# Split-precision (high and low F32R) cross-attention scores for the prompt tiles of the second layer's mixing phase

A Trainium2 kernel in raw Bass, reviewed for correctness before it was run.

## The reference

~~~python
import jax, jax.numpy as jnp
from jax import lax
import numpy as np
D_MODEL = 1024
BATCH = 1
SEQ = 2048
DEPTH = 2
DEC_BATCH = 8
DEC_SEQ = 16
PAST_LEN = 128
CHUNK = 64
N_PAST_CHUNKS = 8
PAST_BAND = N_PAST_CHUNKS * CHUNK
BAND = (N_PAST_CHUNKS + 1) * CHUNK
MIX_WIDTH = 3 * D_MODEL // 4
X_WIDTH = D_MODEL // 4
D_INNER = MIX_WIDTH + X_WIDTH
HD_A = 64
H_A = MIX_WIDTH // HD_A
REL_CLIP = 128
DK_B = 128
DV_B = 128
H_B = MIX_WIDTH // DK_B
H_X = 4
HD_X = X_WIDTH // H_X
N_MEM = 256
N_MIXERS = 2
N_A = (DEPTH + 1) // 2
N_B = DEPTH // 2
D_PROJ = 3 * MIX_WIDTH + X_WIDTH + D_INNER
EPS = 1e-6
NEG = -1e30
F32 = jnp.float32
kernel_name = 'hybrid_streaming_encoder_step'
def rmsnorm(x, g):
    x32 = x.astype(F32)
    y = x32 * lax.rsqrt(jnp.mean(x32 * x32, axis=-1, keepdims=True) + EPS)
    return (y * g.astype(F32)).astype(x.dtype)
def heads(t, h, d):
    return t.reshape(*t.shape[:-1], h, d)
def rel_bias_lookup(table, dist):
    idx = jnp.clip(dist, -REL_CLIP, REL_CLIP) + REL_CLIP
    return table[:, idx].astype(F32)
def band_attn_prompt(q, k, v, table):
    b, t = q.shape[:2]
    nc = t // CHUNK
    qc = q.reshape(b, nc, CHUNK, H_A, HD_A)
    pad = ((0, 0), (N_PAST_CHUNKS, 0), (0, 0), (0, 0), (0, 0))
    kp = jnp.pad(k.reshape(b, nc, CHUNK, H_A, HD_A), pad)
    vp = jnp.pad(v.reshape(b, nc, CHUNK, H_A, HD_A), pad)
    kb = jnp.concatenate([kp[:, j:j + nc] for j in range(N_PAST_CHUNKS + 1)], axis=2)
    vb = jnp.concatenate([vp[:, j:j + nc] for j in range(N_PAST_CHUNKS + 1)], axis=2)
    s = jnp.einsum('bcqhd,bckhd->bchqk', qc, kb).astype(F32) * (HD_A ** -0.5)
    dist = PAST_BAND + jnp.arange(CHUNK)[:, None] - jnp.arange(BAND)[None, :]
    s = s + rel_bias_lookup(table, dist)
    valid = (jnp.arange(BAND) // CHUNK)[None, :] >= (N_PAST_CHUNKS - jnp.arange(nc))[:, None]
    s = jnp.where(valid[None, :, None, None, :], s, NEG)
    p = jax.nn.softmax(s, axis=-1).astype(v.dtype)
    o = jnp.einsum('bchqk,bckhd->bcqhd', p, vb)
    return o.reshape(b, t, MIX_WIDTH)
def band_attn_sample(q, k, v, k_cache, v_cache, table):
    b, s_len = q.shape[:2]
    L = k_cache.shape[1]
    kk = jnp.concatenate([k_cache.astype(k.dtype), k], axis=1)
    vv = jnp.concatenate([v_cache.astype(v.dtype), v], axis=1)
    s = jnp.einsum('bqhd,bkhd->bhqk', q, kk).astype(F32) * (HD_A ** -0.5)
    dist = L + jnp.arange(s_len)[:, None] - jnp.arange(L + s_len)[None, :]
    s = s + rel_bias_lookup(table, dist)
    p = jax.nn.softmax(s, axis=-1).astype(v.dtype)
    o = jnp.einsum('bhqk,bkhd->bqhd', p, vv)
    return o.reshape(b, s_len, MIX_WIDTH)
def hgrn2_inputs(a, b, c, lb):
    q = heads(a, H_B, DK_B).astype(F32)
    z = heads(b, H_B, DK_B).astype(F32)
    i = heads(c, H_B, DV_B).astype(F32)
    lbh = lb.reshape(H_B, DK_B)
    log_f = jnp.logaddexp(jnp.log(lbh), jnp.log1p(-lbh) + jax.nn.log_sigmoid(z))
    k = (1.0 - lbh) * jax.nn.sigmoid(-z)
    return q, k, i, log_f
def hgrn2_block(S, q, k, i, log_f):
    t = q.shape[1]
    A = jnp.cumsum(log_f, axis=1)
    causal = jnp.tril(jnp.ones((t, t), dtype=bool))
    diff = A[:, :, None] - A[:, None, :]
    decay = jnp.exp(jnp.where(causal[None, :, :, None, None], diff, -jnp.inf))
    attn = jnp.einsum('bthk,btshk,bshk->bhts', q, decay, k)
    o = jnp.einsum('bhts,bshv->bthv', attn, i) + jnp.einsum('bthk,bhkv->bthv', q * jnp.exp(A), S)
    a_last = A[:, -1]
    S_new = jnp.exp(a_last)[..., None] * S + jnp.einsum('bshk,bshv->bhkv', k * jnp.exp(a_last[:, None] - A), i)
    return S_new, o
def hgrn2_prompt(q, k, i, log_f):
    b, t = q.shape[:2]
    nb = t // CHUNK
    def to_blocks(u):
        return u.reshape(b, nb, CHUNK, *u.shape[2:]).swapaxes(0, 1)
    S0 = jnp.zeros((b, H_B, DK_B, DV_B), F32)
    S, o = lax.scan(lambda S, xs: hgrn2_block(S, *xs), S0,
                    (to_blocks(q), to_blocks(k), to_blocks(i), to_blocks(log_f)))
    return S, o.swapaxes(0, 1).reshape(b, t, H_B, DV_B)
def hgrn2_out(o, g, dtype):
    o = rmsnorm(o, g.reshape(H_B, DV_B))
    return o.reshape(*o.shape[:-2], MIX_WIDTH).astype(dtype)
def mem_kv(mem, g, w):
    kv = rmsnorm(mem, g) @ w
    return heads(kv[..., :X_WIDTH], H_X, HD_X), heads(kv[..., X_WIDTH:], H_X, HD_X)
def cross_attn(q, mk, mv):
    s = jnp.einsum('bthd,bmhd->bhtm', q, mk.astype(q.dtype)).astype(F32) * (HD_X ** -0.5)
    p = jax.nn.softmax(s, axis=-1).astype(q.dtype)
    o = jnp.einsum('bhtm,bmhd->bthd', p, mv.astype(q.dtype))
    return o.reshape(*o.shape[:-2], X_WIDTH)
def in_proj(x, g, w):
    p = rmsnorm(x, g) @ w
    m = MIX_WIDTH
    return (p[..., :m], p[..., m:2 * m], p[..., 2 * m:3 * m],
            heads(p[..., 3 * m:3 * m + X_WIDTH], H_X, HD_X), p[..., 3 * m + X_WIDTH:])
def out_proj(x, mix_o, xq, mk, mv, gate, w):
    y = jnp.concatenate([mix_o, cross_attn(xq, mk, mv)], axis=-1) * jax.nn.silu(gate)
    return x + y @ w
def setup_inputs(seed: int = 0) -> dict:
    key = jax.random.key(seed)
    ks = jax.random.split(key, 18)
    band_len = min(PAST_BAND, PAST_LEN)
    def nrm(k, shape, s=1.0):
        return s * jax.random.normal(k, shape, F32)
    return {
        'x_prompt': nrm(ks[0], (BATCH, SEQ, D_MODEL)),
        'x_sample': nrm(ks[1], (DEC_BATCH, DEC_SEQ, D_MODEL)),
        'cache_a_k': nrm(ks[2], (N_A, DEC_BATCH, band_len, H_A, HD_A)),
        'cache_a_v': nrm(ks[3], (N_A, DEC_BATCH, band_len, H_A, HD_A)),
        'state_b': nrm(ks[4], (N_B, DEC_BATCH, H_B, DK_B, DV_B), 0.3),
        'cache_mem_k': nrm(ks[5], (DEPTH, DEC_BATCH, N_MEM, H_X, HD_X)),
        'cache_mem_v': nrm(ks[6], (DEPTH, DEC_BATCH, N_MEM, H_X, HD_X)),
        'mem_prompt': nrm(ks[7], (BATCH, N_MEM, D_MODEL)),
        'ln_g': 1.0 + nrm(ks[8], (DEPTH, D_MODEL), 0.02),
        'w_in': nrm(ks[9], (DEPTH, D_MODEL, D_PROJ), D_MODEL ** -0.5),
        'w_out': nrm(ks[10], (DEPTH, D_INNER, D_MODEL), D_INNER ** -0.5),
        'rel_bias_table': nrm(ks[11], (N_A, H_A, 2 * REL_CLIP + 1), 0.5),
        'lower_bounds': nrm(ks[12], (N_B, MIX_WIDTH)),
        'hgrn_norm_g': 1.0 + nrm(ks[13], (N_B, MIX_WIDTH), 0.02),
        'mem_norm_g': 1.0 + nrm(ks[14], (DEPTH, D_MODEL), 0.02),
        'w_mem_kv': nrm(ks[15], (DEPTH, D_MODEL, 2 * X_WIDTH), D_MODEL ** -0.5),
        'final_g': 1.0 + nrm(ks[16], (D_MODEL,), 0.02),
    }
def reference(x_prompt, x_sample, cache_a_k, cache_a_v, state_b, cache_mem_k, cache_mem_v, mem_prompt,
              ln_g, w_in, w_out, rel_bias_table, lower_bounds, hgrn_norm_g, mem_norm_g, w_mem_kv, final_g):
    lb_all = jnp.cumsum(jax.nn.softmax(lower_bounds.astype(F32), axis=0), axis=0)
    lb_all = lb_all - lb_all[:1]
    xp, xs = x_prompt, x_sample
    ak_p, av_p, sb_p, mk_pl, mv_pl, ak_s, av_s, sb_s = [], [], [], [], [], [], [], []
    for l in range(DEPTH):
        j = l // N_MIXERS
        mk_p, mv_p = mem_kv(mem_prompt, mem_norm_g[l], w_mem_kv[l])
        a_p, b_p, c_p, xq_p, g_p = in_proj(xp, ln_g[l], w_in[l])
        a_s, b_s, c_s, xq_s, g_s = in_proj(xs, ln_g[l], w_in[l])
        if l % N_MIXERS == 0:
            k_p, v_p = heads(b_p, H_A, HD_A), heads(c_p, H_A, HD_A)
            o_p = band_attn_prompt(heads(a_p, H_A, HD_A), k_p, v_p, rel_bias_table[j])
            k_s, v_s = heads(b_s, H_A, HD_A), heads(c_s, H_A, HD_A)
            o_s = band_attn_sample(heads(a_s, H_A, HD_A), k_s, v_s, cache_a_k[j], cache_a_v[j], rel_bias_table[j])
            keep = min(PAST_BAND, k_p.shape[1])
            ak_p.append(k_p[:, -keep:])
            av_p.append(v_p[:, -keep:])
            ak_s.append(k_s)
            av_s.append(v_s)
        else:
            S_p, o = hgrn2_prompt(*hgrn2_inputs(a_p, b_p, c_p, lb_all[j]))
            o_p = hgrn2_out(o, hgrn_norm_g[j], xp.dtype)
            S_s, o = hgrn2_block(state_b[j].astype(F32), *hgrn2_inputs(a_s, b_s, c_s, lb_all[j]))
            o_s = hgrn2_out(o, hgrn_norm_g[j], xs.dtype)
            sb_p.append(S_p.astype(xp.dtype))
            sb_s.append(S_s.astype(state_b.dtype))
        xp = out_proj(xp, o_p, xq_p, mk_p, mv_p, g_p, w_out[l])
        xs = out_proj(xs, o_s, xq_s, cache_mem_k[l], cache_mem_v[l], g_s, w_out[l])
        mk_pl.append(mk_p)
        mv_pl.append(mv_p)
    y_prompt = rmsnorm(xp, final_g)
    y_sample = rmsnorm(xs, final_g)
    return (y_prompt, y_sample, jnp.stack(ak_p), jnp.stack(av_p), jnp.stack(sb_p), jnp.stack(mk_pl), jnp.stack(mv_pl),
            jnp.stack(ak_s), jnp.stack(av_s), jnp.stack(sb_s))
_drawn_inputs = setup_inputs
def setup_inputs(seed=0):
    import zlib
    import numpy as np
    out = dict(_drawn_inputs(seed))
    spreads = {}
    factors = {'hgrn_norm_g': 6.024, 'mem_norm_g': 2.773, 'final_g': 2.858}
    for name, (base, spread) in spreads.items():
        noise = np.random.default_rng([zlib.crc32(name.encode()), seed]).standard_normal(out[name].shape)
        drawn = base * np.exp(spread * noise) if base else spread * noise
        out[name] = __import__('jax').numpy.asarray(drawn.astype(out[name].dtype))
    for name, factor in factors.items():
        out[name] = (out[name] * factor).astype(out[name].dtype)
    return out
~~~

## The kernel before

This version passed the check below.

Parts that the change does not touch are left out, as marked.

~~~python
from contextlib import ExitStack
import concourse.bass as bass
from concourse import mybir
F32 = mybir.dt.float32
F32R = mybir.dt.float32r
U32 = mybir.dt.uint32
ALU = mybir.AluOpType
ACT = mybir.ActivationFunctionType
AX_X = mybir.AxisListType.X
P = 128
D = 1024
KD = D // P
SEQ = 2048
NT = SEQ // P
TS = NT
NTOK = SEQ + P
SB, SL = 8, 16
MIX = 768
MG = MIX // P
HA, HD = 12, 64
HX = 4
NMEM = 256
XW = HX * HD
NG = (3 * MIX + XW + D) // P
CHUNK = 64
BAND = 640
CLIP = 128
EPS = 1e-6
DEPTH = 2
BIG = 1e30
GQ, GK, GV, GX, GG = 0, MG, 2 * MG, 3 * MG, 3 * MG + 2
HALF, SHALF = 2 * P, P // 2
PASSES, TERMS, WPAIRS = NT // 4, 7, NG // 2
STEPS = TERMS * WPAIRS
ORDER = [0, 1, 2] + list(range(GG // 2, NG // 2)) + list(range(3, GG // 2))
# ... lines 36 to 50 left out
BLOCKS = [(0, 512), (512, 512), (1024, 384), (1408, 384), (1792, 384)]
NBLK = len(BLOCKS)
# ... lines 53 to 70 left out
class Semaphores:
# ... lines 72 to 75 left out
    def __call__(self, name):
        self.held.append(self.ctx.enter_context(self.nc.semaphore(name)))
        return self.held[-1]
    def software(self, name):
        return self._software.enter_context(self.nc.semaphore(name))
# ... lines 81 to 112 left out
class Early:
    COUNT, TILES = 5, [TS, 0, 1, 2, 3]
# ... lines 115 to 144 left out
class Opening:
    RING = 5
    SWIDE = 2 * P + P
# ... lines 148 to 177 left out
    def load(self, sp, v, l, n):
        mk, mv = (v[name][l].rearrange("b (t p) h d -> p (b t) (h d)", p=P) for name in ("cache_mem_k", "cache_mem_v"))
        ak, av = (v[name][0].rearrange("b s h d -> s b (h d)") for name in ("cache_a_k", "cache_a_v"))
        def cols(g, count):
            return v["proj"][g:g + count, :, SEQ:NTOK].rearrange("g p n -> p g n")
        def part(src, g, i):
            return src[:, SB * i:SB * (i + 1), g * P:(g + 1) * P]
        for at, to, src, done in ((0, self.raw[0], part(mk, 0, 0), self.s_raw[0]), (1, self.raw[1], part(mk, 0, 1), self.s_raw[0]),
# ... lines 186 to 196 left out
class Sample:
    STEPS = 4
# ... lines 199 to 236 left out
    def carry(self, nc, act, i):
# ... lines 238 to 243 left out
        nc.scalar.copy(two(self.qm[2 * m], m)[:, :, 0], two(self.qm[m], m)[:, :, 0])
        nc.scalar.copy(two(self.km[2 * m], m)[:, :, 1], two(self.km[m], m)[:, :, 1]).then_inc(self.s_ca, 1)
class Halves:
    SLOTS = TERMS + 2
    SUMS = {0: ((0, 0), (1, 1), ALU.add), 2: ((1, 0), (0, 0), ALU.subtract), 4: ((0, 1), (1, 1), ALU.subtract),
            5: ((0, 0), (0, 1), ALU.add), 6: ((1, 0), (1, 1), ALU.add)}
    PLAIN = {1: (0, 0), 3: (1, 1)}
# ... lines 251 to 278 left out
    MADE = {0: {0: 1, 2: 2, 4: 3, 5: 4, 6: 5}, 1: {0: 1, 6: 2, 2: 3, 5: 4, 4: 5}}
# ... lines 280 to 287 left out
    def high(self, nc, act, p, j):
        if j in self.SUMS:
            act.wait_ge(self.s_add, 5 * p + self.MADE[min(p, 1)][j])
        nc.scalar.copy(self.of(self.hi, p, j), self.source(p, j)).then_inc(self.s_hi, 1)
    def low(self, nc, dve, p, j):
        dve.wait_ge(self.s_hi, TERMS * p + j + 1)
        nc.vector.tensor_tensor(self.of(self.lo, p, j), self.source(p, j), self.of(self.hi, p, j).bitcast(F32),
                                ALU.subtract).then_inc(self.s_lo, 1)
class Terms:
    SUMS = {0: ((0, 0), (1, 1), ALU.add), 1: ((1, 0), (1, 1), ALU.add), 3: ((0, 0), (0, 1), ALU.add),
            5: ((1, 0), (0, 0), ALU.subtract), 6: ((0, 1), (1, 1), ALU.subtract)}
    PLAIN = {2: (1, 1), 4: (0, 0)}
    ON_DVE, ON_POOL = (0, 1, 3), (5, 6)
# ... lines 301 to 378 left out
    def low(self, nc, dve, step):
# ... lines 380 to 383 left out
        nc.vector.scalar_tensor_tensor(out=self.lo[j][:], in0=self.source(step), scalar=scale_of(column(step // TERMS), self.l),
                                       in1=self.hi[j][:].bitcast(F32), op0=ALU.mult, op1=ALU.subtract).then_inc(self.s_lo, 1)
class Room:
    WIDE = 2 * (HALF + SHALF)
# ... lines 388 to 402 left out
def hybrid_encoder(nc, x_prompt, x_sample, cache_a_k, cache_a_v, state_b, cache_mem_k, cache_mem_v, mem_prompt,
# ... lines 404 to 407 left out
    with top, nc.allow_non_contiguous_dma(reason="channel vectors onto partitions, and the small bias table"):
        def dram(name, shape):
            return nc.dram_tensor(name, shape, F32, kind="Internal").ap()
        def sb_in(ctx):
            return lambda name, shape, dt=F32: ctx.enter_context(nc.sbuf_tensor(name, shape, dt))
        def sb_far_in(ctx):
            return lambda name, shape, dt=F32: ctx.enter_context(nc.sbuf_tensor(name, shape, dt, side="right"))
        def ps_in(ctx):
            return lambda name, shape, dt=F32: ctx.enter_context(nc.psum_tensor(name, shape, dt))
# ... lines 417 to 510 left out
def begin(nc, sem, sb_in, ps_in, v, x, w, x_of, keep):
# ... lines 512 to 514 left out
    RING, PIECES, PER = 5, 8, 2
    order = ["m0", "m1", TS, 0, 1, 2, 3]
    S_ALL = len(order)
    s_in = [sem(f"bg_in{i}") for i in range(S_ALL)]
    HELD = [0, 1, 2, 3, 0, 1, 0, 1]
# ... lines 520 to 531 left out
    LAST = S_ALL - 1
# ... lines 533 to 538 left out
    with ExitStack() as ctx:
# ... lines 540 to 548 left out
        TP = [[ps(f"bg_tp{i}{h}", [P, 512]) for h in range(2)] for i in range(2)]
        KV = [ps(f"bg_kv{i}", [P, 512]) for i in range(4)]
        with nc.Block() as block:
# ... lines 552 to 601 left out
            def _(act):
# ... lines 603 to 612 left out
                def values(l):
                    act.wait_ge(s_piece, PIECES // DEPTH * (l + 1))
                    for t in range(2):
                        nc.scalar.copy(kv[:, 2 * l + t], KV[2 * l + t][:]).then_inc(s_kvev, 1)
                def keys(l):
                    act.wait_ge(s_kt, l + 1)
# ... lines 619 to 659 left out
            def _(dve):
# ... lines 661 to 683 left out
                dve.wait_ge(s_gt, 1)
                nc.vector.tensor_tensor(lbd[:], lbraw[:], lbraw[:], ALU.subtract).then_inc(s_lbx, 1)
                for s in range(S_ALL):
                    if s + 2 < S_ALL:
# ... lines 688 to 778 left out
def project(nc, l, sem, ps_in, v, x, w, x_of, proj, keep, room, early, samp, opening):
    ident, g_ln, neg_half = v["ident"], v["g_ln"], v["neg_half"]
    ALL, TILES = PASSES * STEPS, 4 * (PASSES - 1)
# ... lines 782 to 788 left out
    TURNS = [(0, 0), (1, 0), (2, 0), (0, 1), (3, 1), (4, 1), (3, 0), (4, 0), (1, 1), (2, 1)]
    ON_ACT = [(2, 0), (4, 1), (4, 0), (2, 1)]
    LOWS = {5: 1, 6: 3, 8: 0, 10: 2, 12: 4, 13: 5, 14: 6}
    if l:
        x.evacuated = 8
    RAWS, TURNED = x.evacuated, len(TURNS) * l
# ... lines 795 to 802 left out
    COUNT = {plain: 0, gate: 1, forget: 2}
# ... lines 804 to 815 left out
    NOUT, LATER = (3, 13) if l else (2, 11)
    def stored(q):
        return 16 * sum(1 + 2 * (i < WPAIRS) for i in range(q % NOUT, q + 1, NOUT))
    with ExitStack() as ctx:
# ... lines 820 to 834 left out
        TP = ps(f"pj{l}_tp", [P, 512])
        SPACE = [B76[:, 0], B76[:, 1], B1[:], B52[:, 1], B4[:], B52[:, 0], TP[:], B3[:]]
        BANK = [B1[:], B52[:, 1], B4[:], B52[:, 0], B3[:], B76[:, 1], B76[:, 0]]
# ... lines 838 to 856 left out
        with nc.Block() as block:
# ... lines 858 to 975 left out
            def _(act):
                def copy(step):
                    q, j = divmod(step, TERMS)
                    n = x.width(q // WPAIRS)
                    act.wait_ge(s_mm, step + 1)
                    if j == 0:
                        if q >= NOUT:
                            act.wait_ge(s_st[q % NOUT], stored(q - NOUT))
                        nc.scalar.copy(halves(q, 0, 0, "both"), twice(BANK[0][:, 0:n], n)).then_inc(s_cp, 1)
                    else:
                        row, h = (1, 0) if j == 1 else (0, 1)
                        nc.scalar.copy(half(q, row, h), BANK[j][:, 0:n]).then_inc(s_cp, 1)
                def sigmoid(q, row):
                    cols, sig = row_of(q, row), sig_of(q)
# ... lines 990 to 1247 left out
class Next:
    MASKED, BLK = 6, P // 4
    ROWS, LATE_ROWS = (0, 1, 2, 3, 6, 7, 4, 5), (6, 7)
# ... lines 1251 to 1264 left out
    def load_queries(self, sp, proj, t):
        sp.dma_start(self.xq[:], self.cols(proj, GX, 2, t)).then_inc(self.s_ldq, 16)
    def load_tile(self, sp, proj, kgate, t):
        for buf, src in ((self.q, self.cols(proj, GQ, MG, t)), (self.f, self.cols(proj, GK, MG, t)), (self.k, self.cols(kgate, 0, MG, t))):
# ... lines 1269 to 1273 left out
def sample_mix(nc, sem, sb_in, sb_far_in, ps_in, v, o_s, woh, wol, wor, samp, ahead):
    ident, proj, seqmask, neg_half = v["ident"], v["proj"], v["seqmask"], v["neg_half"]
    l, LEVELS, QUADS, QR, H3 = 1, 5, 4, 32, MG // 2
    ROWS, PLAIN_ROWS = Next.ROWS, (4, 5)
# ... lines 1278 to 1287 left out
    with ExitStack() as ctx:
# ... lines 1289 to 1311 left out
        XA = ps("sm_X", [P, 4 * 512])
        X = [XA[:, 512 * i:512 * (i + 1)] for i in range(4)]
        TP = [ps(f"sm_TP{i}", [P, 512]) for i in range(2)]
        OB = ps("sm_OB", [P, 1024])
# ... lines 1316 to 1325 left out
        with nc.Block() as block:
# ... lines 1327 to 1348 left out
            def _(pool):
# ... lines 1350 to 1376 left out
                for r in PLAIN_ROWS:
                    pool.wait_ge(s_wh, r + 1)
                    nc.gpsimd.tensor_tensor(wol[:, ROWS[r]], wraw[r], woh[:, ROWS[r]].bitcast(F32), ALU.subtract).then_inc(s_wlp, 1)
                pool.wait_ge(s_ms, 1)
                nc.gpsimd.tensor_tensor(rs[:], ms[:], neg_half[:, 0:MG], ALU.pow).then_inc(s_rs, 1)
# ... lines 1382 to 1513 left out
            def _(dve):
# ... lines 1515 to 1550 left out
                def weights_low(r):
                    k = ROWS[r]
                    dve.wait_ge(s_wh, r + 1)
                    nc.vector.scalar_tensor_tensor(out=wol[:, k], in0=wraw[r], scalar=gain(k), in1=woh[:, k].bitcast(F32),
                                                   op0=ALU.mult, op1=ALU.subtract).then_inc(s_wl, 1)
                link(nc.vector.tensor_reduce(ind[:], seqmask[:].rearrange("p (b two) -> p two b", two=2), AX_X, ALU.add))
                link(nc.vector.tensor_scalar(par[:], ind[:], -BIG, BIG, ALU.mult, ALU.add))
# ... lines 1558 to 1594 left out
            def _(act):
                def keys_copy(b):
                    act.wait_ge(s_kt, b + 1)
                    nc.scalar.copy(kT[b // 4][:, :, 2 * P * (b % 4):2 * P * (b % 4 + 1)], TP[b % 2][:].rearrange("p (g n) -> p g n", g=2)).then_inc(s_ke, 1)
                def six_copy(dst, s_turned, s_done):
                    act.wait_ge(s_turned, 1)
                    for c in range(2):
                        nc.scalar.copy(dst[:, 384 * c:384 * c + 384], TP[c][:, 0:384]).then_inc(s_done, 1)
                def exp(u):
                    act.wait_ge(s_mn, u + 1)
                    nc.scalar.activation(se[u][:], se[u][:], ACT.Exp, bias=mn[:, u:u + 1], scale=-1.0,
                                         accum_out=tot[:, u:u + 1]).then_inc(s_exp, 1)
                def probs(u):
                    act.wait_ge(s_xt, u + 1)
                    nc.scalar.copy(pt[u][:], TP[u % 2][:]).then_inc(s_xp, 1)
                def decay(h):
                    act.wait_ge(s_o, h + 1)
# ... lines 1612 to 1649 left out
def prompt_band(nc, l, sem, sb_in, sb_far_in, ps_in, v, early, opening):
    ident, proj, mem_kT, mem_v, seqmask = (v[n] for n in ("ident", "proj", "mem_kT", "mem_v", "seqmask"))
    PAIRS, RING, LOW = KD, Opening.RING, 3
    TILES = NT + 1
    U_ALL = TILES * PAIRS
    XP, QUADS, QR = HX // 2, 4, 32
    SWIDE = Opening.SWIDE
    FIRST = (6, 0, 7, 1, 2, 3, 4, 5)
# ... lines 1658 to 1672 left out
    with ExitStack() as ctx:
# ... lines 1674 to 1707 left out
        SC, TP = [six[:, 0], six[:, 1]], six[:, 2]
        OB = ps("pb_OB", [P, 512])
        OP = ps("pb_OP", [P, 512])
# ... lines 1711 to 1714 left out
        KEYS = [own, late, [opening.k2], [own[0]], [late[0]], [vspare[:, 0]], [own[0]], [late[0]]]
        VALS = [[vspare[:, 0], vspare[:, 1]], [vspare[:, 2], kspare], [opening.v2], [own[1]], [late[1]], [vspare[:, 1]],
                [vspare[:, 2]], [own[1]]]
        TURN = [OP[:], SC[0][:, 512:1024], SC[1][:, 512:1024]]
# ... lines 1719 to 1755 left out
        FROM = [[0, 1536], [896, 2432]]
# ... lines 1757 to 1766 left out
        with nc.Block() as block:
            @block.sync
            def _(sp):
# ... lines 1770 to 1772 left out
                def load_queries(T):
                    sp.dma_start(q[T % 2][:], cols(GQ, MG, T)).then_inc(s_ldq[T % 2], 16)
                    sp.dma_start(xq[T % 2][:], cols(GX, 2, T)).then_inc(s_ldq[T % 2], 16)
                def load_keys(T):
                    slot = T % RING
# ... lines 1778 to 1787 left out
                def cached(bufs, src, g, s_in):
                    n = 2 * SB // len(bufs) if len(bufs) == 2 else SB
                    for i, buf in enumerate(bufs):
                        part = src[:, i * n:(i + 1) * n, g * P:(g + 1) * P]
                        if len(buf.shape) == 4:
                            part = part.rearrange("p (a b) n -> p a b n", a=2)
                            for a in range(2):
                                sp.dma_start(buf[:, a], part[:, a]).then_inc(s_in, 16)
                        else:
                            sp.dma_start(buf, part).then_inc(s_in, 16)
                mk, mv = (v[n][l].rearrange("b (t p) h d -> p (b t) (h d)", p=P) for n in ("cache_mem_k", "cache_mem_v"))
                ak, av = (v[n][0].rearrange("b s h d -> s b (h d)") for n in ("cache_a_k", "cache_a_v"))
# ... lines 1800 to 1803 left out
                def load_weights(k):
                    sp.dma_start(wraw[:, k], v["w_out"][l, k * P:(k + 1) * P]).then_inc(s_w[k], 16)
                def band_bias(part, s_in):
                    sp.dma_start(bias[:, :, part], bass.AP(v["ext"].tensor, P - 1 + part.start,
                                                           [[767, P], [P * 768, HA], [1, part.stop - part.start]])).then_inc(s_in, 16)
                def store_values(T):
                    sp.wait_ge(s_va, T + 1)
# ... lines 1811 to 1920 left out
            def _(pe):
# ... lines 1922 to 1932 left out
                def scores_sample(u, p):
# ... lines 1934 to 1949 left out
                    if p >= XP:
                        if p == XP:
                            pe.wait_ge(s_ldk[0], 16)
                        for h in range(2):
                            po = HD * h
                            nc.tensor.matmul(SC[h][:, 2 * P:3 * P], q[0][po:po + HD, p - XP], kring[po:po + HD, p - XP, 0:P],
                                             start=True, stop=True).then_inc(s_sc, 1)
                def scores(u):
                    T, p = step(u)
                    if p == 0:
                        pe.wait_ge(s_ldq[T % 2], 32 * (T // 2 + 1))
                        if T:
                            pe.wait_ge(s_ldk[T % 2], 16 * (T // 2 + 1))
# ... lines 1963 to 1973 left out
                    if is_cross(T, p):
                        for h in range(2):
                            po = HD * h
                            nc.tensor.matmul(scores_at(u, h, u % 2, NMEM // P), xq[T % 2][po:po + HD, p - MG],
                                             mem_kT[po:po + HD, l, p - MG], start=True, stop=True).then_inc(s_sc, 1)
                        return
                    n = tiles_of(T, p)
# ... lines 1981 to 2159 left out
            def _(dve):
# ... lines 2161 to 2227 left out
                def low_part(job, b):
                    dve.wait_ge(s_yh, 2 * job + b + 1)
                    nc.vector.tensor_tensor(y_of(yl, job, b), y_of(y, job, b),
                                            yh[job % 2][:, 4 * b:4 * b + 4].bitcast(F32).rearrange("p k n -> p (k n)"),
                                            ALU.subtract).then_inc(s_yl, 1)
                def add(job, half):
                    dve.wait_ge(s_op, 2 * job + half + 1)
# ... lines 2235 to 2311 left out
            def _(act):
# ... lines 2313 to 2322 left out
                def low(u, h):
                    T, p = step(u)
                    at = low_of(tiles_of(T, p)) * P
                    act.wait_ge(s_tp, 2 * u + h + 1)
                    nc.scalar.copy(pt[u % 2][h][:, 0:at], turned_to(u, h)[:, 0:at]).then_inc(s_eva, 1)
                def keys_low(p, r):
                    n = rounds_before(p) + r
# ... lines 2330 to 2336 left out
                def values_low(T):
                    act.wait_ge(s_tv, T + 1)
                    if T == RING:
                        act.wait_ge(s_vo, 16)
                    nc.scalar.copy(vring[:, T % RING, 0:384], (TP if T < 2 else SC[1])[:, 0:384]).then_inc(s_va, 1)
                def keys_out_low(n, dst):
                    act.wait_ge(s_tk, n + 1)
                    if n:
                        act.wait_ge(s_gr, U_ALL)
                    nc.scalar.copy(dst[:, 0:384], TP[:, 0:384]).then_inc(s_tka, 1)
                def weights_high(i):
                    k = FIRST[i]
                    act.wait_ge(s_w[k], 16)
                    nc.scalar.copy(woh[:, k], wraw[:, k]).then_inc(s_wh, 1)
                def y_high(job, b):
                    act.wait_ge(s_y, 2 * job + b + 1)
# ... lines 2353 to 2407 left out
def prompt_hgrn(nc, l, sem, sb_in, ps_in, v, o_s, woh, wol, wor, ahead):
    ident, proj, mem_kT, mem_v, neg_half = (v[n] for n in ("ident", "proj", "mem_kT", "mem_v", "neg_half"))
    LEVELS, MASKED, STEPS, CHUNKS, LATE, BLK = 8, Next.MASKED, 7, 2 * KD, 11, Next.BLK
    JOBS = NT + 1
# ... lines 2412 to 2420 left out
    s_hv, s_sq, s_ms, s_rs, s_o, s_ot, s_y, s_yh, s_yl = (
        sem(f"hg_{n}") for n in ("hv", "sq", "ms", "rs", "o", "ot", "y", "yh", "yl"))
    s_op, s_xadd, s_fsq, s_fms, s_frs, s_out = (sem(f"hg_{n}") for n in ("op", "xadd", "fsq", "fms", "frs", "out"))
    s_xs, s_mn, s_exp, s_inv, s_rb, s_xt, s_xa, s_xd, s_pv, s_gm = (
        sem(f"hg_{n}") for n in ("xs", "mn", "exp", "inv", "rb", "xt", "xa", "xd", "pv", "gm"))
    with ExitStack() as ctx:
        sb, ps = sb_in(ctx), ps_in(ctx)
        q, f, k, tT, gt, xq, masks = ahead.q, ahead.f, ahead.k, ahead.vT, ahead.gate, ahead.xq, ahead.own
        qm = {m: sb(f"hg_q{m}", [P, MIX]) for m in (1, 2, 4, 8, 16, 32, 64, 128)}
        km = {m: sb(f"hg_k{m}", [P, MIX]) for m in (2, 4, 8, 16, 32, 64, 128)}
        tm = {m: sb(f"hg_t{m}", [P, MIX // m]) for m in (2, 4, 8, 16, 32, 64, 128)}
        qm[0], km[0], km[1], tm[1] = q, k, k, f
        am = sb("hg_a", [P, MIX])
        near = sb("hg_near", [P, MG * BLK])
        inat = [sb(f"hg_inat{i}", [P, MIX]) for i in range(2)]
        knat = sb("hg_knat", [P, 2, 512])
        st = sb("hg_state", [P, MIX])
        xt = [sb(f"hg_x{i}", [P, D]) for i in range(2)]
        se = sb("hg_se", [P, HX * NMEM])
        pt = sb("hg_pt", [P, HX * NMEM])
        mn, tot, rs = (sb(f"hg_{n}", [P, HX]) for n in ("mn", "tot", "rs"))
        rb = sb("hg_rb", [P, HX, HD])
        o = sb("hg_o", [P, MIX])
        junk = sb("hg_junk", [P, D], mybir.dt.bfloat16)
        ssq, ms, rs6 = (sb(f"hg_{n}", [P, MG]) for n in ("ssq", "ms", "rs6"))
        fs, fm, fr = (sb(f"hg_{n}", [P, 2]) for n in ("fs", "fm", "fr"))
        y = [sb(f"hg_y{i}", [P, 512]) for i in range(2)]
        yh = sb("hg_yh", [P, KD, P], F32R)
        yl = sb("hg_yl", [P, KD, P], F32R)
        fg = sb("hg_fg", [P, D])
        SC = [ps(f"hg_SC{i}", [P, 512]) for i in range(3)]
        TP = ps("hg_TP", [P, 1024])
        OB = [ps(f"hg_OB{i}", [P, 512]) for i in range(2)]
        OP = ps("hg_OP", [P, 512])
        GROUPS = (0, 1, 2, 6, 3, 4, 5, 7)
        def heads_of(c):
            return [(h, slice(h * P, (h + 1) * P), slice((h - H3 * c) * P, (h - H3 * c + 1) * P)) for h in range(H3 * c, H3 * c + H3)]
        def three(a):
            return a.rearrange("p (h n) -> p h n", n=P)
        def two(a, width):
            return a[:].rearrange("p (n two m) -> p n two m", two=2, m=width)
        def tile_of(job):
            return TS if job == 0 else job - 1
        def order_of(t):
            kv = [("kv", 0), ("kv", 1)] if t else []
            return [0, 1, 2, ("x", 0), ("x", 1), 3] + kv + [4, 5, 6, 7]
        place_of = {}
        owner = []
        for t in range(NT + 1):
            for what in (order_of(t) if t < NT else [("kv", 0), ("kv", 1)]):
                place_of[t, what] = len(owner)
                owner.append((t, what))
        def bank(t, what):
            return place_of[t, what] % 3
        def sum_of(job, half):
            return SC[bank(NT - 1, LEVELS - 1)] if (job, half) == (JOBS - 1, 0) else OP
        def blocks(a):
            return a.rearrange("p (h n) -> p h n", n=BLK)
        with nc.Block() as block:
            @block.sync
            def _(sp):
                def load_values(t):
                    wait(sp, s_tv, t)
                    ahead.load_values(sp, proj, t)
                def load_queries(t):
                    wait(sp, s_xs, t)
                    ahead.load_queries(sp, proj, t)
                def load_tile(t):
                    sp.wait_ge(s_lv, LEVELS * (t - 1) + 2)
                    sp.wait_ge(s_st, STEPS * (t - 1) + 1)
                    sp.wait_ge(s_ca, STEPS * (t - 1) + 1)
                    ahead.load_tile(sp, proj, v["kgate"], t)
                def load_gate(job):
                    sp.wait_ge(s_y, 2 * job)
                    ahead.load_gate(sp, proj, tile_of(job))
                def load_x(job):
                    wait(sp, s_stx[job % 2], 16 * (job // 2))
                    sp.dma_start(xt[job % 2][:], v["x_mid"][tile_of(job)]).then_inc(s_ldx[job % 2], 16)
                sp.dma_start(fg[:], bass.AP(v["final_g"].tensor, 0, [[0, P], [1, D]])).then_inc(s_ldf, 16)
                load_x(0)
                load_x(1)
                for t in range(NT):
                    if t + 1 < NT:
                        load_values(t + 1)
# ... lines 2505 to 2564 left out
            N_INIT = 3
            @block.tensor
            def _(pe):
# ... lines 2568 to 2633 left out
                def project(job, first, last):
                    for c in range(first, last):
                        half, s = divmod(c, KD)
                        to = sum_of(job, half)
                        if s == 0:
                            wait(pe, s_xadd, 2 * job if job == JOBS - 1 else 2 * job + half)
                        if s % 4 == 0:
                            pe.wait_ge(s_yh, 2 * job + s // 4 + 1)
                        cs = slice(half * 512, half * 512 + 512)
                        g = GROUPS[s]
                        nc.tensor.matmul(to[:], yh[:, s], woh[:, g, cs], start=(s == 0), stop=False)
                        nc.tensor.matmul(to[:], yh[:, s], wol[:, g, cs], start=False, stop=False)
                        if s % 4 == 0:
                            pe.wait_ge(s_yl, 2 * job + s // 4 + 1)
                        ins = nc.tensor.matmul(to[:], yl[:, s], woh[:, g, cs], start=False, stop=(s == KD - 1))
                        if s == KD - 1:
                            ins.then_inc(s_op, 1)
                def cross_scores(t):
                    pe.wait_ge(s_ldq, 16 * (t + 1))
                    sc = [claim(t, ("x", c)) for c in range(2)]
                    for g in range(2):
                        for c in range(2):
                            po = HD * c
                            ins = nc.tensor.matmul(sc[c][:, g * NMEM:(g + 1) * NMEM], xq[po:po + HD, g], mem_kT[po:po + HD, l, g],
                                                   start=True, stop=True)
                    ins.then_inc(s_xs, 1)
                def cross_turn(t):
                    pe.wait_ge(s_y, 2 * t + 2)
                    for c in range(2):
                        pe.wait_ge(s_exp, HX * t + HX)
                        for i in range(4):
                            at = 512 * c + i * P
                            ins = nc.tensor.transpose(TP[:, at:at + P], se[:, at:at + P], ident[:])
                        ins.then_inc(s_xt, 1)
                def cross_values(t):
                    pe.wait_ge(s_xa, t + 1)
                    pe.wait_ge(s_xd, t + 1)
                    for g in range(2):
                        for i in range(2):
                            for e in range(2):
                                h = 2 * g + e
                                ins = nc.tensor.matmul(OB[g][HD * e:HD * e + HD, 384:512], mem_v[:, l, i, h * HD:(h + 1) * HD],
                                                       pt[:, h * NMEM + i * P:h * NMEM + (i + 1) * P], start=(i == 0), stop=(i == 1))
                    ins.then_inc(s_pv, 1)
                def turn_keys(t):
# ... lines 2679 to 2758 left out
            def _(dve):
# ... lines 2760 to 2785 left out
                def low_part(job, c):
                    dve.wait_ge(s_yh, 2 * job + c + 1)
                    nc.vector.tensor_tensor(yl[:, 4 * c:4 * c + 4].rearrange("p k n -> p (k n)"), y[c][:],
                                            yh[:, 4 * c:4 * c + 4].bitcast(F32).rearrange("p k n -> p (k n)"),
                                            ALU.subtract).then_inc(s_yl, 1)
                def add(job, half):
                    dve.wait_ge(s_op, 2 * job + half + 1)
# ... lines 2793 to 2838 left out
                                              blocks(SC[bank(t, i)][:, 0:MG * BLK])).then_inc(s_cp, 1)
                def copy_near(t):
                    dve.wait_ge(s_cp, MASKED * (t + 1))
                    for b in range(2, 4):
                        rows = slice(b * BLK, (b + 1) * BLK)
                        ins = nc.vector.tensor_copy(three(am[rows])[:, :, rows], blocks(near[rows]))
                    ins.then_inc(s_low, 1)
                def least(t, c):
                    dve.wait_ge(s_xs, t + 1)
                    nc.vector.tensor_reduce(mn[:, c:HX:2], SC[bank(t, ("x", c))][:].rearrange("p (h n) -> p h n", n=NMEM), AX_X, ALU.min
                                            ).then_inc(s_mn, 1)
                def inverse(t):
                    dve.wait_ge(s_exp, HX * t + HX)
                    nc.vector.reciprocal(rs[:], tot[:]).then_inc(s_inv, 1)
                def weights_low(r):
                    k = Next.ROWS[r]
                    nc.vector.scalar_tensor_tensor(out=wol[:, k], in0=wor[:, k], scalar=v["g_hgrn"][:, k:k + 1],
                                                   in1=woh[:, k].bitcast(F32), op0=ALU.mult, op1=ALU.subtract).then_inc(ahead.s_wl, 1)
                first_product(0)
                gate(0, 0)
                gate(0, 1)
                dve.wait_ge(ahead.s_out, 16 * MG)
                step(0, 1)
                step(0, 2)
                dve.wait_ge(s_init, N_INIT)
                for t in range(NT):
                    if t:
                        mean(t - 1, 0)
                        norm(t - 1, 0)
                        mean(t - 1, 1)
                        norm(t - 1, 1)
                    place(t, 0)
                    place(t, 1)
                    if t:
                        gate(t, 0)
                    place(t, 2)
                    low_part(t, 0)
# ... lines 2876 to 2890 left out
                        state(t - 1, 1)
                    step(t, 5)
                    inverse(t)
                    step(t, 6)
                    add(t, 0)
                    place(t, 4)
                    place(t, 5)
                    step(t, 7)
                    copy_near(t)
                    if t:
                        final_mean(t - 1)
                    if t + 1 < NT:
                        first_product(t + 1)
                        step(t + 1, 1)
                    if t:
                        final_scale(t - 1)
                    if t + 1 < NT:
                        step(t + 1, 2)
                mean(NT - 1, 0)
                mean(NT - 1, 1)
                norm(NT - 1, 0)
                norm(NT - 1, 1)
                gate(NT, 0)
                low_part(NT, 0)
                gate(NT, 1)
                add(NT - 1, 1)
                low_part(NT, 1)
                state(NT - 1, 0)
                state(NT - 1, 1)
                final_mean(NT - 1)
                final_scale(NT - 1)
                add(NT, 0)
                add(NT, 1)
                final_mean(NT)
                last_scale(0)
                last_scale(1)
            @block.scalar
            def _(act):
                def carry(t, i):
# ... lines 2930 to 2932 left out
                    else:
                        act.wait_ge(s_st, STEPS * t + i - 1)
                        act.wait_ge(s_ca, STEPS * t + i - 1)
                    nc.scalar.copy(two(qm[2 * m], m)[:, :, 0], two(qm[m], m)[:, :, 0])
                    nc.scalar.copy(two(km[2 * m], m)[:, :, 1], two(km[m], m)[:, :, 1]).then_inc(s_ca, 1)
                def values(t):
                    act.wait_ge(s_tv, t + 1)
                    nc.scalar.copy(inat[t % 2][:, 0:384], TP[:, 0:384]).then_inc(s_ia, 1)
                    nc.scalar.copy(inat[t % 2][:, 384:MIX], TP[:, 512:896]).then_inc(s_id, 1)
                def keys(t):
                    for c in range(2):
                        act.wait_ge(s_kn, 2 * t + c + 1)
                        wait(act, s_gm, 2 * t)
                        nc.scalar.copy(knat[:, c], TP[:, 512 * c:512 * c + 512]).then_inc(s_knd if c else s_kna, 1)
                def probs(t):
                    for c in range(2):
                        act.wait_ge(s_xt, 2 * t + c + 1)
                        nc.scalar.copy(pt[:, 512 * c:512 * c + 512], TP[:, 512 * c:512 * c + 512]).then_inc(s_xd if c else s_xa, 1)
                def y_high(job, c):
                    act.wait_ge(s_y, 2 * job + c + 1)
                    if c:
                        wait(act, s_op, 2 * job)
                    nc.scalar.copy(yh[:, 4 * c:4 * c + 4].rearrange("p k n -> p (k n)"), y[c][:]).then_inc(s_yh, 1)
                def exp(t, c):
                    act.wait_ge(s_mn, 2 * t + c + 1)
                    wait(act, s_inv, t)
                    for g in range(2):
                        h = 2 * g + c
                        nc.scalar.activation(se[:, h * NMEM:(h + 1) * NMEM], SC[bank(t, ("x", c))][:, g * NMEM:(g + 1) * NMEM], ACT.Exp,
                                             bias=mn[:, h:h + 1], scale=-1.0, accum_out=tot[:, h:h + 1]).then_inc(s_exp, 1)
                def copy_half(t):
                    act.wait_ge(s_lv, LEVELS * t + MASKED + 1)
                    for b in (0, 2):
                        rows = slice(b * BLK, (b + 1) * BLK)
                        ins = nc.scalar.copy(three(am[rows])[:, :, (b + 1) * BLK:(b + 2) * BLK],
                                             blocks(SC[bank(t, MASKED)][rows, 0:MG * BLK]))
                    ins.then_inc(s_c6, 1)
                def copy_far(t):
                    act.wait_ge(s_lv, LEVELS * (t + 1))
                    nc.scalar.copy(three(am[0:2 * BLK])[:, :, 2 * BLK:P],
                                   SC[bank(t, LEVELS - 1)][0:2 * BLK, 0:MG * 2 * BLK].rearrange("p (h n) -> p h n", h=MG)).then_inc(s_c7, 1)
                def copy_near(t):
                    act.wait_ge(s_cp, MASKED * (t + 1))
                    for b in range(2):
                        rows = slice(b * BLK, (b + 1) * BLK)
                        ins = nc.scalar.copy(three(am[rows])[:, :, rows], blocks(near[rows]))
                    ins.then_inc(s_full, 1)
                def squares(t, c):
                    act.wait_ge(s_hv, 2 * t + c + 1)
                    wait(act, s_ms, 2 * t + c - 1)
                    for h, hs, at in heads_of(c):
                        ins = nc.scalar.activation(junk[:, hs], OB[c][:, at], ACT.Square, accum_out=ssq[:, h:h + 1])
                    ins.then_inc(s_sq, 1)
                def final_square(job):
                    act.wait_ge(s_xadd, 2 * job + 2)
                    wait(act, s_fms, job - 1)
                    nc.scalar.activation(junk[:], xt[job % 2][:], ACT.Square, accum_out=fs[:, job % 2:job % 2 + 1]).then_inc(s_fsq, 1)
                y_high(0, 0)
                y_high(0, 1)
                act.wait_ge(ahead.s_out, 16 * MG)
                carry(0, 1)
                carry(0, 2)
                for t in range(NT):
                    values(t)
                    carry(t, 3)
                    if t:
                        y_high(t, 0)
                        y_high(t, 1)
                        final_square(t - 1)
                    exp(t, 0)
                    exp(t, 1)
                    carry(t, 4)
                    carry(t, 5)
                    probs(t)
                    carry(t, 6)
                    copy_half(t)
                    carry(t, 7)
                    copy_near(t)
                    copy_far(t)
                    if t + 1 < NT:
                        carry(t + 1, 1)
                    keys(t)
                    squares(t, 0)
                    squares(t, 1)
                    if t + 1 < NT:
                        carry(t + 1, 2)
                y_high(NT, 0)
                y_high(NT, 1)
                final_square(NT - 1)
                final_square(NT)
_INS = ['x_prompt', 'x_sample', 'cache_a_k', 'cache_a_v', 'state_b', 'cache_mem_k', 'cache_mem_v', 'mem_prompt',
        'ln_g', 'w_in', 'w_out', 'rel_bias_table', 'lower_bounds', 'hgrn_norm_g', 'mem_norm_g', 'w_mem_kv', 'final_g']
_OUTS = [(1, 2048, 1024), (8, 16, 1024), (1, 1, 512, 12, 64), (1, 1, 512, 12, 64), (1, 1, 6, 128, 128),
         (2, 1, 256, 4, 64), (2, 1, 256, 4, 64), (1, 8, 16, 12, 64), (1, 8, 16, 12, 64), (1, 8, 6, 128, 128)]
def kernel(**inputs):
    import numpy as _np
    import concourse.bacc as _bacc
    from concourse import mybir as _mybir
    from concourse.bass_utils import run_bass_kernel_spmd as _run
    nc = _bacc.Bacc("TRN2", target_bir_lowering=False, num_devices=1)
    arrays, args = {}, []
    for name in _INS:
        a = _np.ascontiguousarray(inputs[name])
        arrays[f"in_{name}_dram"] = a
        args.append(nc.dram_tensor(f"in_{name}_dram", a.shape, _mybir.dt.from_np(a.dtype), kind="ExternalInput").ap())
    for i, shape in enumerate(_OUTS):
        args.append(nc.dram_tensor(f"out_{i}_dram", shape, F32, kind="ExternalOutput").ap())
# ... lines 3040 to 3043 left out
~~~

## The change

The prompt cross-attention scores in `prompt_hgrn` were plain fp32 matmuls of `xq` against `mem_kT`. This version splits the memory keys once, and each tile's queries once per trip, into a rounded F32R high part made on ScalarE and an F32R remainder made on VectorE. Each score block then accumulates three F32R products: high·high, high·low and low·high. The query buffer `xq` can be reloaded as soon as its split is done, instead of after the scores.

~~~diff
--- before.py
+++ after.py
@@ -2447,8 +2447,11 @@
         y = [sb(f"hg_y{i}", [P, 512]) for i in range(2)]
         yh = sb("hg_yh", [P, KD, P], F32R)
         yl = sb("hg_yl", [P, KD, P], F32R)
         fg = sb("hg_fg", [P, D])
+        kxh, kxl = (sb(f"hg_kx{n}", [P, 2, NMEM], F32R) for n in "hl")
+        xqh, xql = (sb(f"hg_xq{n}", [P, 2, P], F32R) for n in "hl")
+        s_kxh, s_kxl, s_xqh, s_xql = (sem(f"hg_{n}") for n in ("kxh", "kxl", "xqh", "xql"))
         SC = [ps(f"hg_SC{i}", [P, 512]) for i in range(3)]
         TP = ps("hg_TP", [P, 1024])
         OB = [ps(f"hg_OB{i}", [P, 512]) for i in range(2)]
         OP = ps("hg_OP", [P, 512])
@@ -2482,9 +2485,9 @@
                 def load_values(t):
                     wait(sp, s_tv, t)
                     ahead.load_values(sp, proj, t)
                 def load_queries(t):
-                    wait(sp, s_xs, t)
+                    wait(sp, s_xql, t)
                     ahead.load_queries(sp, proj, t)
                 def load_tile(t):
                     sp.wait_ge(s_lv, LEVELS * (t - 1) + 2)
                     sp.wait_ge(s_st, STEPS * (t - 1) + 1)
@@ -2648,15 +2651,18 @@
                         ins = nc.tensor.matmul(to[:], yl[:, s], woh[:, g, cs], start=False, stop=(s == KD - 1))
                         if s == KD - 1:
                             ins.then_inc(s_op, 1)
                 def cross_scores(t):
-                    pe.wait_ge(s_ldq, 16 * (t + 1))
+                    pe.wait_ge(s_xql, t + 1)
+                    if t == 0:
+                        pe.wait_ge(s_kxl, 1)
                     sc = [claim(t, ("x", c)) for c in range(2)]
                     for g in range(2):
-                        for c in range(2):
-                            po = HD * c
-                            ins = nc.tensor.matmul(sc[c][:, g * NMEM:(g + 1) * NMEM], xq[po:po + HD, g], mem_kT[po:po + HD, l, g],
-                                                   start=True, stop=True)
+                        for part, (a, b) in enumerate(((xqh, kxh), (xqh, kxl), (xql, kxh))):
+                            for c in range(2):
+                                rows = slice(HD * c, HD * c + HD)
+                                ins = nc.tensor.matmul(sc[c][:, g * NMEM:(g + 1) * NMEM], a[rows, g], b[rows, g],
+                                                       start=(part == 0), stop=(part == 2))
                     ins.then_inc(s_xs, 1)
                 def cross_turn(t):
                     pe.wait_ge(s_y, 2 * t + 2)
                     for c in range(2):
@@ -2853,8 +2859,14 @@
                 def weights_low(r):
                     k = Next.ROWS[r]
                     nc.vector.scalar_tensor_tensor(out=wol[:, k], in0=wor[:, k], scalar=v["g_hgrn"][:, k:k + 1],
                                                    in1=woh[:, k].bitcast(F32), op0=ALU.mult, op1=ALU.subtract).then_inc(ahead.s_wl, 1)
+                def queries_low(t):
+                    dve.wait_ge(s_xqh, t + 1)
+                    nc.vector.tensor_tensor(xql[:], xq[:], xqh[:].bitcast(F32), ALU.subtract).then_inc(s_xql, 1)
+                dve.wait_ge(s_kxh, 1)
+                nc.vector.tensor_tensor(kxl[:], mem_kT[:, l], kxh[:].bitcast(F32), ALU.subtract).then_inc(s_kxl, 1)
+                queries_low(0)
                 first_product(0)
                 gate(0, 0)
                 gate(0, 1)
                 dve.wait_ge(ahead.s_out, 16 * MG)
@@ -2905,8 +2917,9 @@
                     if t:
                         final_scale(t - 1)
                     if t + 1 < NT:
                         step(t + 1, 2)
+                        queries_low(t + 1)
                 mean(NT - 1, 0)
                 mean(NT - 1, 1)
                 norm(NT - 1, 0)
                 norm(NT - 1, 1)
@@ -2986,8 +2999,14 @@
                 def final_square(job):
                     act.wait_ge(s_xadd, 2 * job + 2)
                     wait(act, s_fms, job - 1)
                     nc.scalar.activation(junk[:], xt[job % 2][:], ACT.Square, accum_out=fs[:, job % 2:job % 2 + 1]).then_inc(s_fsq, 1)
+                def queries_high(t):
+                    act.wait_ge(s_ldq, 16 * (t + 1))
+                    wait(act, s_xs, t)
+                    nc.scalar.copy(xqh[:], xq[:]).then_inc(s_xqh, 1)
+                nc.scalar.copy(kxh[:], mem_kT[:, l]).then_inc(s_kxh, 1)
+                queries_high(0)
                 y_high(0, 0)
                 y_high(0, 1)
                 act.wait_ge(ahead.s_out, 16 * MG)
                 carry(0, 1)
@@ -3015,8 +3034,9 @@
                     squares(t, 0)
                     squares(t, 1)
                     if t + 1 < NT:
                         carry(t + 1, 2)
+                        queries_high(t + 1)
                 y_high(NT, 0)
                 y_high(NT, 1)
                 final_square(NT - 1)
                 final_square(NT)
~~~

## The check

The check is the build for the chip, then a run in the instruction-level simulator with its race detector on. The run must end, and the outputs must be finite and agree with the reference within bounds. The ways it can end:

A. it passes
B. a data race: two accesses to the same memory (SBUF, PSUM or DRAM) that nothing orders, a PSUM bank conflict among them
C. a semaphore race: a wait that different increments can meet, or an increment or clear that is not ordered with a wait and can change what the wait sees
D. deadlock or hang: instructions wait on each other for ever, whether the build finds the cycle, the simulator stops, or the run times out
E. NaN or inf turns up in an output or on the way
F. wrong values: finite, but they differ from the reference by more than the check allows
G. a read of memory that was never written or still holds another tile's data, or an access out of bounds
H. the build refuses the kernel: no space, an operand or instruction that the hardware rules do not allow, or a check of the builder such as low-precision accumulation
I. the chip stops the program with an error

## The review, before the run

**`xq`.** The DMA in `load_queries` writes it. `queries_high` (ScalarE) and `queries_low` (VectorE) read it, and the tensor engine no longer does.
- ScalarE waits `s_ldq` for `16 * (t + 1)`. VectorE is behind ScalarE through `s_xqh >= t + 1`.
- The reload for tile t waits `s_xql >= t`. That means `queries_low(t-1)` has finished, and therefore `queries_high(t-1)` too.
- Only one query load is in flight, so no other increment can satisfy the `s_ldq` wait.

**`xqh` and `xql`.** PE waits `s_xql >= t + 1`, which implies `s_xqh >= t + 1`.
- Rewriting `xqh` for t waits `s_xs >= t`, so `cross_scores(t-1)` has finished. That scores call had itself waited for VectorE's read of `xqh`.
- `xql` is rewritten after `s_xqh >= t + 1`, so it inherits the same order.

**`kxh` and `kxl`.** Each is written once. PE waits `s_kxl >= 1` at t = 0, and VectorE had waited `s_kxh`. `mem_kT` dates from an earlier block.

**Counts.** `queries_high` and `queries_low` each run once before the loop and 15 times under `t + 1 < NT`, giving 16. `cross_scores` needs 16, and `s_xs` still rises once per tile.

**Deadlock.** VectorE's `queries_low(t+1)` now waits for ScalarE to pass `squares(t, 1)` and `carry(t+1, 2)`.
- `squares(t, 1)` needs `s_ms >= 2t`, which is `mean(t-1, 1)`, early in VectorE's trip t.
- `carry(t+1, 2)` needs `step(t+1, 1)`, which VectorE has already issued.
- The next VectorE operation was `mean(t, 0)`, which was already going to wait for `squares(t, 0)`. One new demand is that `s_hv` for the second half arrives before `norm(t, 0)`. The halves use separate `OB` banks, so this looks safe.
- The sync queue must issue `load_queries(t+1)` without waiting on VectorE's trip t+1. That part is hidden. The visible waits (`s_tv`, `s_lv`, `s_st`, `s_ca`, `s_y`, `s_stx`) all belong to trip t or an earlier one.

**PSUM.** The two `c` groups interleave, but `sc[0]` and `sc[1]` are different banks of the three.
- Within a bank, the `g = 0` group finishes at `part == 2` before `g = 1` sets `start`. The Trainium skill's PSUM page says `start` clears written-bits and not data, so the finished columns survive.
- The row tiles at 0 and 64 never target the same bank. Each output is 128 × 256 fp32, half a bank.

**Shapes and dtypes.** `mem_kT[:, l]` is [128, 2, 256] and `xq[:]` is [128, 2, 128], matching the new tiles. Both matmul operands are F32R and written as F32R by a compute engine, the same pattern as `yh` and `yl`. A K = 64 F32R row tile has no visible precedent here, though nothing in the code or pages forbids it.

**Numerics.** Only low·low is dropped, as in the existing `project` products. Sign and scale remain in the operands, so `least` and `exp` are unchanged.

**Early writes.** `kxh` and the other new tiles are written before `wait_ge(ahead.s_out, 16 * MG)`, which protects older stores still in flight.
- The new tiles follow `fg`, about 105 KB into this phase's allocations.
- `fg`, `xt`, `y` and `yh` are also written before that wait. The protected area therefore appears to lie lower, around `qm`, `km` and `tm`.

**Space (least trusted).** This phase already allocates about 105,300 bytes per partition, and the change adds 2·2048 + 2·1024 = 6144.
- `woh` and `wol` take 65,536. `wor` probably shares storage, since the earlier version could hardly fit otherwise.
- The `ahead` buffers take about 17,400 plus masks, the memory keys and values 8192, and `o_s` and `ident` a few thousand more.
- That comes to roughly 202–206 KB before the change. The skill's SBUF page gives about 208 KiB (212,992 bytes) usable, so it should fit with little to spare. Four more semaphores are a smaller risk.

Chances: A 68%, B 6%, C 2%, D 5%, E 1%, F 3%, G 2%, H 12%, I 1%.

Forecast: A.

## The result

The version passed the check. It also gave the right result on a Trainium2 chip.

## Which parts matter

Each of these was run through the same check:

- the change without its part at lines 2652 to 2658 (from `pe.wait_ge(s_ldq, 16 * (t + 1))`) of the kernel before: failed with a data race ("RaceCondition: Single-core race (core 0) / READ(hg_xq) without proper synchronization with prior op WRITE(hg_xq) that updates hg_ldq to 32, but this READ only waited on hg_ldq >= 16 since its last clear or decrement (392 increments before that are not counted). The prior op is SDMA packets on HWDGE queue of SP (qSPDynamicHW) engines 0,1,2,3,4,5,6,7,8,9,10,11,12,13,14,15 (#1168 on engine 0). / Prior Instruction I-33026 :  SP DMACopy wait:S[hg_xql]>=1 out=[dt.float32@hg_xq_set:[[256, 128], [128, 2], [1, 128]]] in=[dt.float32@proj_set+5013632:[[2176, 128], ")
- the change without its part at lines 2990 to 3019 (from `y_high(0, 0)`) of the kernel before: deadlocked ("DeadlockException: Deadlock detected! / simulate(): machine quiescent with 46 timeline(s) still parked — deadlock: /   core 0 I-33024: parked on SemWait { wait: SyncWait { sync_type: semaphore, id: 204, ant_name: Some("hg_tv"), wait_mode: sem_ge_imm, wait_value: Some(1), wait_reg: None }, receive_overhead_ns: 0 }")

## Why

The change puts a split stage between the load of `xq` and the tensor engine. The safety argument is one chain of handoffs, and two of its links were tested by leaving parts out.

**Reload of `xq`.** The gate moved from `wait(sp, s_xs, t)` to `wait(sp, s_xql, t)`. That is enough only because `cross_scores` no longer reads `xq`.
- `queries_low(t)` is the last reader. It waits `s_xqh` at `t + 1`, so the ScalarE read is over too.
- The run without the `cross_scores` part shows this pairing. The matmuls still read `xq` behind `s_ldq >= 16`, while the reload was released by `S[hg_xql]>=1`. The detector reported a write that takes `hg_ldq` to 32 against a read that had waited only for 16. That the reader is the matmul is an inference: it is the one reader of `xq` in that variant not ordered by `s_xql`.
- Gating the reload on `s_xqh` instead would leave VectorE's read of `xq` unordered with the DMA (not run).

**Reuse of `xqh` and `xql`.** There is one buffer of each.
- `queries_high` holds `wait(act, s_xs, t)`, so the matmuls of the previous tile are done before `xqh` is rewritten.
- `queries_low` writes `xql` only after `s_xqh` reaches `t + 1`, so it inherits that order.
- By the printed waits the same order also reaches both engines another way: `least(t, c)` on VectorE waits `s_xs`, and `exp(t, c)`, ahead of `queries_high(t + 1)` on ScalarE, waits the `s_mn` that `least` raises. The `s_xs` wait states the order directly (dropping it was not run).

**Keys.** ScalarE copies `kxh` before `queries_high(0)`. VectorE then waits `s_kxh >= 1` ahead of `queries_low(0)` and `first_product(0)`. PE waits `s_kxl >= 1` at `t == 0`.
- The run without the ScalarE part removes the only shown increments of `s_kxh` and `s_xqh`, so VectorE stops at `dve.wait_ge(s_kxh, 1)` with no producer.
- The printed line names a wait on `hg_tv` for 1, which fits `load_values(1)` on the sync queue. The steps from VectorE to that wait are not printed.

**Position in the queues.** In VectorE order, `step(t + 1, 1)` and `step(t + 1, 2)` come before `queries_low(t + 1)`. In ScalarE order, `carry(t + 1, 2)` comes before `queries_high(t + 1)`. ScalarE waits there for VectorE's earlier step, and VectorE waits afterwards for ScalarE's copy, so the visible waits form no cycle. Moving `queries_low(t + 1)` above `step(t + 1, 1)` would, by these waits, close one (not run).

**PSUM groups.** `("x", 0)` and `("x", 1)` take consecutive places, so `place_of[t, what] % 3` gives two different banks.
- Within one `cross_scores` call, interleaving the two `c` groups therefore does not open two groups in one bank, and the row tiles at 0 and 64 write different banks.
- Within a bank, `g = 0` reaches `part == 2` before `g = 1` sets `start`.
- The Trainium skill's PSUM page says such a start clears written-bits, not data, so the finished columns survive. Putting `part` outside `g` would have let the second start clear the bits of an open group (not run).

**Numbers and space.** Each remainder is taken from the very value the matmul uses, `xqh[:].bitcast(F32)` or `kxh[:].bitcast(F32)`. Of the four products, only low·low is left out. The pass shows the result is within bounds. It also shows that the extra 6144 bytes per partition and four semaphores fit.

**Not settled.** The margins in error and space are not shown. No run tested the `s_xs` wait, the queue positions or the bank order alone.

## On a chip

The version also gave the right result on a Trainium2 chip, so the open question is narrow: that run shows neither the error margin nor whether F32R rounds on the chip exactly as it does in the simulator. Nothing shown states that rounding.

## The review in hindsight

The forecast of A was right. The deciding step was to follow each buffer through its new readers: "the tensor engine no longer does", together with the reload waiting for `queries_low(t-1)`. The run without the `cross_scores` part confirms that this removed read is what makes the earlier reload legal.

The PSUM argument on separate banks and on `g = 0` finishing before `g = 1` starts holds by the printed loop order and `place_of`. The deadlock section followed the ScalarE order to `squares(t, 1)` and `carry(t+1, 2)`, and the pass agrees with it.

The space estimate was rightly marked as the least trusted place. The sum of about 105,300 bytes and the added 6144 agree with the shapes printed, and the pass closes what the left-out allocations kept open. One sentence is too broad: the row tiles at 0 and 64 write different banks within one tile, but `place_of` gives bank 1 to the row tile at 64 for t = 0 and to the row tile at 0 for t = 1, in separate calls.

## What to carry to other kernels

When a staging step is put between a load and its consumer, move the reload gate and the consumer's operand together. A gate on the new step does not by itself cover an engine outside that step that still reads the raw buffer, and one run here raced, by the inference above, for that reason. Check also that each new semaphore has its producer on the engine meant to raise it, since a wait without one can stop the whole block and the first printed wait may be on another semaphore. When several accumulation groups that each set `start` are interleaved, give groups that are open together separate banks or separate quadrants of a bank, because a start clears the written-bits over the whole bank in the quadrants it writes.
